# A change to a kernel

A Trainium2 kernel in raw Bass. Each change is traced through the code before it is run; then its result is given, and at the end why.

## The inputs

From the reference program:

~~~python
D_MODEL = 1024
BATCH = 1
SEQ = 512
DEPTH = 1
EPS = 1e-6
NEG = -1e30
A_HEADS = 8
A_KV_HEADS = 2
A_HEAD_DIM = 64
WINDOW = 128
BLOCK = 128
N_BUCKETS = 32
MAX_DISTANCE = 128
B_HEADS = 8
Q_LORA = 384
KV_LORA = 256
NOPE_DIM = 64
ROPE_DIM = 32
V_DIM = 64
ROPE_THETA = 10000.0
A_WIDTH = A_HEADS * A_HEAD_DIM
B_WIDTH = B_HEADS * V_DIM
MIX_WIDTH = A_WIDTH + B_WIDTH
IN_SPLITS = (A_WIDTH, A_KV_HEADS * A_HEAD_DIM, A_KV_HEADS * A_HEAD_DIM, Q_LORA, KV_LORA, ROPE_DIM)
IN_WIDTH = sum(IN_SPLITS)
N_EXPERTS = 16
EXPERT_FF = 1024
CAPACITY_FACTOR = 2
GRID_W = 64
CTX_LEN = 256
N_MIXERS = 2
A_HEADS_2 = 4
A_DK = 128
A_DV = 256
N_DIR = 2
CHUNK = 64
D_FF = 2816
A_PROJ = 2 * A_HEADS_2 * A_DK + A_HEADS_2 * A_DV + D_MODEL + 2 * N_DIR * A_HEADS_2
N_A = sum(1 for i in range(DEPTH) if i % N_MIXERS == 0)
N_B = DEPTH - N_A
_drawn_inputs = setup_inputs
def setup_inputs(seed=0):
    out = dict(first_inputs(seed))
    for name, value in second_inputs(seed + 1).items():
        if name != "x":
            out[name + "_2"] = value
    return out
def setup_inputs(seed=0):
    import zlib
    import numpy as np
    out = dict(_drawn_inputs(seed))
    spreads = {}
    factors = {'a_sink': 8.0,
     'b_mod_2': 3.183,
     'g_mix_2': 3.853,
     'g_ffn_2': 5.35,
     'a_head_gain_2': 8.0,
     'f_b_conv_2': 8.0}
    for name, (base, spread) in spreads.items():
        noise = np.random.default_rng([zlib.crc32(name.encode()), seed]).standard_normal(out[name].shape)
        drawn = base * np.exp(spread * noise) if base else spread * noise
        out[name] = __import__('jax').numpy.asarray(drawn.astype(out[name].dtype))
    for name, factor in factors.items():
        out[name] = (out[name] * factor).astype(out[name].dtype)
    return out
~~~

## The kernel

This version passes the check below. Parts that the changes do not touch are left out, as marked.

~~~python
from contextlib import ExitStack
import math
import numpy as np
import concourse.bass as bass
from concourse import mybir
F32 = mybir.dt.float32
F32R = mybir.dt.float32r
ALU = mybir.AluOpType
ACT = mybir.ActivationFunctionType
AX = mybir.AxisListType
P = 128
S = 512
D = 1024
NT = S // P
KD = D // P
HALF = 512
# ... lines 17 to 22 left out
NEXP, CAP, PAIRS = 16, 64, 8
# ... lines 24 to 38 left out
XR = 24576
# ... lines 40 to 42 left out
QKV = 43136
# ... lines 44 to 89 left out
    def inc(self, name, key=0, by=1):
        shared = SEM_OF.get(name, name)
        self.count[shared] = self.count.get(shared, 0) + by
        self.here[name, key] = self.count[shared]
        return self.sem(name), by
    def at(self, name, key=0):
        return self.sem(name), self.value(name, key)
# ... lines 97 to 122 left out
def program(nc, I, out, known):
# ... lines 124 to 128 left out
    with ctx:
        M = Marks(nc, ctx, known)
        inc, at = M.inc, M.at
        base = -(-nc.sbuf_base // 32) * 32
        SB = ctx.enter_context(nc.sbuf_tensor("sb", [P, WORDS], F32))
# ... lines 134 to 142 left out
        PS = ctx.enter_context(nc.psum_tensor("ps", [P, 8 * HALF], F32))
        def sb(off, *shape):
            n = int(np.prod(shape))
            v = SB[:, off:off + n]
            if len(shape) == 2:
                return v.rearrange("p (a b) -> p a b", a=shape[0])
            if len(shape) == 3:
                return v.rearrange("p (a b c) -> p a b c", a=shape[0], b=shape[1])
            return v
        def view(v, *shape):
            return v.rearrange("p (a b) -> p a b", a=shape[0])
        def bank(b, n=HALF):
# ... lines 155 to 169 left out
        ssq, rs = small(16), small(16)
# ... lines 171 to 202 left out
        x_res = sb(XR, NT, D)
# ... lines 204 to 279 left out
        gfin = sb(QKV + 2048, D)
# ... lines 281 to 323 left out
        hF_lo, hF_x = ([place(f"r_f{n}{k}", (QKV + 3072 + k * S, Z + 4096 + (k - 2) * S, MODROW + (k - 5) * S)[(k >= 2) + (k >= 5)],
# ... lines 325 to 331 left out
        def scatter_bank(i, n):
            return (4, 5, 6, 7, 0, 3, 4, 5)[n] if i == PAIRS - 1 else 4 + n % 2
# ... lines 334 to 336 left out
        def _(pe):
            owner = {}
            turn = [0]
            def claim(b, *freed_by):
                for m in owner.get(b, ()):
                    pe.wait_ge(*at(*m))
                owner[b] = freed_by
                return b
            def nb(key, *freed_by, banks=8):
                b = turn[0] % banks
                turn[0] += 1
                bank_of[key] = claim(b, *freed_by)
# ... lines 349 to 355 left out
            claim(0, ("cols0", 0))
            pe.transpose(bank(0, 8), vrow[0:8, 0, :], ident[0:8, 0:8]).then_inc(*inc("pe_ln1"))
            for t in range(NT):
                pe.wait_ge(*at(f"x_in{t}"))
                half, odd = divmod(t, 2)
                for k in range(KD):
                    b = 4 * half + k // 2
                    if not odd and k % 2 == 0:
                        claim(b, ("xT_l", (half, k)), ("xT_l", (half, k + 1)))
                    tr = pe.transpose(bank(b)[:, (k % 2) * 256 + odd * P:(k % 2) * 256 + (odd + 1) * P],
                                      x_res[:, t, k * P:(k + 1) * P], ident)
                    if odd:
                        tr.then_inc(*inc("pe_xT", (half, k)))
            def keep_busy(b, count):
                for _ in range(count):
                    pe.matmul(bank(b), ident, x_res[:, 0, 0:HALF], start=True, stop=True)
            claim(0, ("xT_l", (0, 0)), ("xT_l", (0, 1)))
            pe.wait_ge(*at("xT_l", (0, 0)))
            pe.wait_ge(*at("xT_l", (0, 1)))
            keep_busy(0, 6)
            for half in range(2):
# ... lines 377 to 379 left out
                for k in range(KD):
# ... lines 381 to 385 left out
                    if half == 0 and k == 2:
                        claim(7, ("cols", 0))
                        pe.wait_ge(*at("vec1_in", "last"))
                        pe.transpose(bank(7, P), vrow[:, 0, :], ident).then_inc(*inc("pe_vec"))
                        claim(6, ("bvec", 0))
# ... lines 391 to 393 left out
                    for i in range(6):
# ... lines 395 to 397 left out
                        tok, col = slice(t * P, (t + 1) * P), slice(c * ZCH, (c + 1) * ZCH)
# ... lines 399 to 419 left out
            def a_scores(b):
                n, g = divmod(b, 2)
                lo, hi = keys(n)
                for i in range(4):
                    h = 4 * g + i
                    x = nb(("As", b, i), ("As", (b, i)), banks=5)
                    r = slice(64 * (h % 2), 64 * (h % 2) + 64)
# ... lines 427 to 440 left out
            for r in range(3):
                claim(5 + r, ("modrow", r))
# ... lines 443 to 499 left out
            def b_scores(u):
# ... lines 501 to 506 left out
                c = slice(n * P, (n + 1) * P)
# ... lines 508 to 518 left out
            def out_squares(i):
                x = claim(7, ("rO1", i))
# ... lines 521 to 603 left out
            for t in range(NT):
# ... lines 605 to 610 left out
                if t == 1:
                    claim(7, ("lgm", 0))
# ... lines 613 to 621 left out
            keep_busy(x, 1)
# ... lines 623 to 626 left out
            def gather(i):
                pe.wait_ge(*at("x_onehot", i))
                for hf in range(2):
                    claim(6 + hf, ("x_xe_" + "da"[hf], i))
# ... lines 631 to 638 left out
                claim(5, ("x_gcol", i))
# ... lines 640 to 642 left out
            def turn_xe(i):
                pe.wait_ge(*at("x_xe_d", i))
                pe.wait_ge(*at("x_xe_a", i))
                for j in range(2):
                    claim(6 + j, ("x_xT_" + "da"[j], i))
# ... lines 648 to 651 left out
            def turn_act(i, e):
                claim(3, ("x_aT", (i, e)))
                pe.wait_ge(*at("x_act", (i, e)))
                for fb in range(4):
                    c, odd = divmod(fb, 2)
                    tr = pe.transpose(bank(3)[:, fb * P:(fb + 1) * P], act[:, 256 * c + odd:256 * (c + 1):2], ident)
                tr.then_inc(*inc("x_pe_aT", (i, e)))
            def scatter(i, n):
                t, hf = divmod(n, 2)
                if n == 0:
                    pe.wait_ge(*at("x_GT", i))
                if n < 2:
                    pe.wait_ge(*at("x_yhi", (i, n)))
                    pe.wait_ge(*at("x_ylo", (i, n)))
                b = claim(scatter_bank(i, n), ("x_add", (i, n)))
                pe.matmul(bank(b), GT[:, t * P:(t + 1) * P], yehi[:, hf * HALF:(hf + 1) * HALF], start=True, stop=False)
                pe.matmul(bank(b), GT[:, t * P:(t + 1) * P], yelo[:, hf * HALF:(hf + 1) * HALF],
                          start=False, stop=True).then_inc(*inc("x_pe_sc", (i, n)))
            def weights(i, n, b, lhsT, adds=None):
                for ch in range(4):
                    c = 24 * i + 4 * n + ch
                    pe.wait_ge(*at(f"w_slot{c % RINGN}", c))
                    for kk in range(2):
# ... lines 675 to 688 left out
            for i in range(PAIRS):
                pe.wait_ge(*at("x_xT_d", i))
                pe.wait_ge(*at("x_xT_a", i))
                weights(i, 0, claim(0, ("x_sil", (i, 0))), tokens(0))
                weights(i, 1, claim(1, ("x_act", (i, 0))), tokens(0), adds=0)
                weights(i, 2, claim(2, ("x_sil", (i, 1))), tokens(1), adds=4)
                turn_act(i, 0)
                claim(4, ("x_GT", i))
                pe.wait_ge(*at("x_selcur", i))
                pe.matmul(bank(4), selcur, posr, start=True, stop=True).then_inc(*inc("x_pe_posb", i))
                weights(i, 3, claim(0, ("x_act", (i, 1))), tokens(1))
                if i + 1 < PAIRS:
                    gather(i + 1)
                pe.wait_ge(*at("x_aT", (i, 0)))
                weights(i, 4, claim(1, ("x_ye_a", (i, 0)), ("x_ye_d", (i, 0))), hidden(0))
                turn_act(i, 1)
                if i + 1 < PAIRS:
# ... lines 706 to 714 stand in the diff
            con = hcT_hi, hcT_lo, CTXN
            def gate_rows(hi, lo, n, name, rounded, rests):
                x = nb(name, (name, 0))
                for k in range(KD):
                    pe.wait_ge(*at(rounded, k))
# ... lines 720 to 736 left out
            def m_bcast(h, d):
                claim(6, ("cb", (h, d)))
                claim(7, ("cb", (h, d)))
# ... lines 740 to 745 left out
            for m_, (kind, j) in enumerate(PROJ):
                pe.wait_ge(*(at("plo", m_) if m_ else at("plo0")))
                w_h, w_l = view(p_hi(m_), KD), view(p_lo(m_), KD)
                if kind in "kq":
                    for (hi, lo, n), name in ((lat, kind + "l"), (con, "kc"))[0:2 if kind == "k" else 1]:
                        if m_ == 0 and name == "kc":
                            gate_rows(*con, "gc", "hcT_h", ("hcT_l", "hcT_l"))
                        for h in (2 * j, 2 * j + 1):
                            c = slice(h % 2 * P, (h % 2 + 1) * P)
# ... lines 755 to 758 left out
                    continue
                for tt in range(NCT if (kind, j) in (("v", 0), ("v", 1)) else 0, 6 if kind == "v" else NT):
                    x = nb((kind, j, tt), ("v_" + "da"[tt % 2], (j, tt)) if kind == "v" else ("osig", (j, tt)))
                    (hi, lo, n), t = (lat, tt) if kind == "o" else (con, tt) if tt < 2 else (lat, tt - 2)
                    for k in range(KD):
                        c = slice(t * P, (t + 1) * P)
# ... lines 765 to 778 left out
            def m_scores(u):
                h, n = divmod(u, 4)
                b = 2 * (u % 2)
                claim(b, ("Mw", u))
                claim(b + 1, ("Mw", u))
                pe.matmul(PS[:, b * HALF + 256:(b + 1) * HALF], qTm[:, h, n * P:(n + 1) * P], kTm[:, h, 0:CTXN], start=True, stop=True)
                pe.matmul(bank(b + 1), qTm[:, h, n * P:(n + 1) * P], kTm[:, h, CTXN:ALLN], start=True, stop=True).then_inc(*inc("pe_Ms", u))
            def m_values(u):
                h = u // 4
                x = 6 + u % 2
                claim(x, ("ym", u))
# ... lines 790 to 803 left out
            for u in range(16):
# ... lines 805 to 809 left out
                claim(4, ("ptM_a", u))
                claim(5, ("ptM_d", u))
# ... lines 812 to 835 left out
            for t in range(NT):
                x, c = bank_of["w2", 0, t], slice(t * P, (t + 1) * P)
# ... lines 838 to 842 left out
            for t in range(NT):
                x, c = bank_of["w2", 0, t], slice(t * P, (t + 1) * P)
# ... lines 845 to 847 left out
            for hf in (1,):
                pe.wait_ge(*at("w2lo", (hf, 1)))
                w_h, w_l = view(wo2_hi[hf], KD), view(wo2_lo[hf], KD)
                for t in range(NT):
                    x = nb(("w2", hf, t), ("x2", (hf, t)))
                    for k in range(KD):
                        c = slice(t * P, (t + 1) * P)
# ... lines 855 to 863 left out
            def down(q, t):
                j = PIECES[q][1]
                hi, lo = view(w_hi(q), 4), view(w_lo(q), 4)
                for hf in range(2):
                    if j in (0, 3):
                        nb(("dn", j // 3, t, hf), ("x3", (j // 3, t, hf)))
# ... lines 870 to 878 left out
            for q, (kind, j) in enumerate(PIECES):
                if (kind, j) == ("down", 5):
                    continue
                pe.wait_ge(*at("wlo", (q, 1)))
                if kind == "up":
                    hi, lo = view(w_hi(q), KD), view(w_lo(q), KD)
                    for f in (2 * j, 2 * j + 1):
                        for i, freed in enumerate(("cv", "gm")):
                            x = nb((("gate", "val")[i], f), (freed, f))
                            c = slice(256 * i + (f % 2) * P, 256 * i + (f % 2 + 1) * P)
# ... lines 889 to 906 left out
        def rotate(eng, buf, x1, x2, tabs, shape, name, key):
# ... lines 908 to 914 left out
            return eng.tensor_tensor(x2, tt[2], tt[3], ALU.add)
        @block.scalar
        def _(eng):
# ... lines 918 to 939 left out
            def x_square(t):
# ... lines 941 to 943 left out
                act_(junk, x_res[:, t, :], ACT.Square, accum_out=ssq[:, t:t + 1]).then_inc(*inc("ssq1", t))
# ... lines 945 to 966 left out
            act_(rs[:, 0:4], rs[:, 0:4], ACT.Sqrt).then_inc(*inc("rs1s"))
            eng.wait_ge(*at("rs1"))
            for t in range(NT):
                eng.wait_ge(*at("pe_z", (t, 1)))
                b = bank(bank_of["z", t, 1])
                copy(zqk[:, t, ZCH:QKW], b[:, 0:QKW - ZCH], scale=rs[:, t:t + 1])
                copy(zr[:, t, 0:2 * ZCH - QKW], b[:, QKW - ZCH:ZCH], scale=rs[:, t:t + 1]).then_inc(*inc("z_a", (t, 1)))
# ... lines 974 to 977 left out
                act_(zsq[:, t, :], zqk[:, t, :], ACT.Square, scale=AD ** -0.5).then_inc(*inc("zsqA", t))
                eng.wait_ge(*at("stA_e", t))
                act_(st[:, t, 0:10], st[:, t, 0:10], ACT.Sqrt).then_inc(*inc("stA_s", t))
# ... lines 981 to 983 left out
                act_(junk[:, 0:CQ], zr[:, t, 128:512], ACT.Square, scale=CQ ** -0.5, accum_out=st[:, t, 10:11])
                act_(junk[:, CQ:CQ + CKV], zr[:, t, 512:768], ACT.Square, scale=CKV ** -0.5, accum_out=st[:, t, 11:12])
                act_(junk[:, 640:672], zr[:, t, 768:800], ACT.Square, scale=ROPE ** -0.5,
                     accum_out=st[:, t, 12:13]).then_inc(*inc("zsqC", t))
                eng.wait_ge(*at("stC_e", t))
                act_(st[:, t, 10:13], st[:, t, 10:13], ACT.Sqrt).then_inc(*inc("stC_s", t))
# ... lines 990 to 1001 left out
            def a_exp(b):
                eng.wait_ge(*at("negA", b))
                for i in range(4):
                    x = 4 * b + i
                    t_ = pA[:, 4 * (b % 2) + i, 0:a_width(b)]
                    act_(t_, t_, ACT.Exp, bias=negA[:, x:x + 1], accum_out=sumA[:, x:x + 1]).then_inc(*inc("Ae", (b, i)))
# ... lines 1008 to 1010 left out
            for b in range(8):
# ... lines 1012 to 1023 left out
                act_(sqA[:, n % 2, 2 * g:2 * g + 2, :], bank(bank_of["Ao", b], 256).rearrange("p (a q) -> p a q", a=2),
                     ACT.Square).then_inc(*inc("sqA", b))
# ... lines 1026 to 1033 left out
            for t in range(NT):
                s_ = sqB[t % 2]
# ... lines 1036 to 1041 left out
                act_(s_[:, 0:768], qb[:, t, :], ACT.Square).then_inc(*inc("sqBq", t))
# ... lines 1043 to 1048 left out
                act_(s_[:, 768:1280].rearrange("p (h w) -> p h w", w=NOPE),
                     kb[:, t, :].rearrange("p (h w) -> p h w", w=BW)[:, :, 0:NOPE], ACT.Square).then_inc(*inc("sqBk", t))
                eng.wait_ge(*at("st2e", t))
                act_(st2[:, :, t, :], st2[:, :, t, :], ACT.Sqrt).then_inc(*inc("st2s", t))
# ... lines 1053 to 1059 left out
            def b_exp(u):
# ... lines 1061 to 1063 left out
                act_(pB[u % 4], bank(bank_of["Bs", u]), ACT.Exp, bias=negB[:, u:u + 1],
                     accum_out=sumB[:, u:u + 1]).then_inc(*inc("Be", u))
            def b_out(g):
# ... lines 1067 to 1069 left out
                act_(sqG[:, g % 2, :] if g >= 2 else sumO[:, 1, 256 * g:256 * g + 256], bank(bank_of["Bo", g], 256),
                     ACT.Square).then_inc(*inc("sqG", g))
# ... lines 1072 to 1095 left out
            act_(rO, rO, ACT.Sqrt).then_inc(*inc("rO2"))
# ... lines 1097 to 1102 left out
            for t in range(NT):
# ... lines 1104 to 1111 left out
                if t == 1:
                    eng.wait_ge(*at("rsce"))
                    act_(rs[:, 12:14], rs[:, 12:14], ACT.Sqrt).then_inc(*inc("rscs"))
                for hf in range(2):
                    eng.wait_ge(*at("x1", (t, 1, hf)))
                    act_(junk2[:, hf * HALF:(hf + 1) * HALF], x_res[:, t, hf * HALF:(hf + 1) * HALF], ACT.Square,
                         accum_out=ssq[:, 4 + 2 * t + hf:5 + 2 * t + hf]).then_inc(*inc("ssq2", (t, hf)))
                eng.wait_ge(*at("rs2e", t))
                act_(rs[:, 4 + t:5 + t], rs[:, 4 + t:5 + t], ACT.Sqrt).then_inc(*inc("rs2s", t))
                if t == 0:
                    eng.wait_ge(*at("xc_in"))
                    for tt in range(NCT):
                        if tt:
                            eng.wait_ge(*at("ssqc", tt - 1))
                        act_(sb(SLOT_AT[7], D), xc[tt], ACT.Square, accum_out=ssq[:, 12 + tt:13 + tt]).then_inc(*inc("ssqc", tt))
                if t == 1:
                    eng.wait_ge(*at("rsc"))
                    for tt in range(NCT):
                        copy(xc[tt], xc[tt], scale=rs[:, 12 + tt:13 + tt]).then_inc(*inc("xc", tt))
# ... lines 1131 to 1150 left out
            for i in range(PAIRS):
# ... lines 1152 to 1157 left out
                copy(actT[0], bank(3).rearrange("p (k q) -> p k q", k=4)).then_inc(*inc("x_aT", (i, 0)))
                if i + 1 < PAIRS:
                    x_rows(i + 1)
                eng.wait_ge(*at("x_pe_aT", (i, 1)))
                copy(actT[1], bank(3).rearrange("p (k q) -> p k q", k=4)).then_inc(*inc("x_aT", (i, 1)))
                y_rows(i, 0)
                if i + 1 < PAIRS:
# ... lines 1165 to 1167 left out
                for hf, done in enumerate(("x_ye_a", "x_ye_d")):
                    s_ = slice(hf * HALF, (hf + 1) * HALF)
                    eng.wait_ge(*at(done, (i, 1)))
                    copy(yehi[:, s_], ye[:, s_], scale=gcol[:, i % 2:i % 2 + 1]).then_inc(*inc("x_yhi", (i, hf)))
            def round_proj(n):
                eng.wait_ge(*at(f"proj{n % 3}", n))
                if n >= 3:
# ... lines 1175 to 1180 stand in the diff
                    eng.wait_ge(*at("ssq3", t - 1))
                act_(sb(T16, D), x_res[:, t, :], ACT.Square, accum_out=ssq[:, 8 + t:9 + t]).then_inc(*inc("ssq3", t))
            def root(t):
                eng.wait_ge(*at("rs3e", t))
                act_(rs[:, 8 + t:9 + t], rs[:, 8 + t:9 + t], ACT.Sqrt).then_inc(*inc("rs3s", t))
            for t in range(3):
                squares(t)
            root(0)
            root(1)
            squares(3)
            root(2)
            root(3)
# ... lines 1193 to 1199 stand in the diff
            for k in range(KD):
                if k % 4 == 1:
                    eng.wait_ge(*at("pe_hT", k))
                    copy(hT_x[k], bank(bank_of["hT", k]), scale=gs1[:, k:k + 1], bias=mc[:, 0, k:k + 1]).then_inc(*inc("hT_a", k))
                    eng.wait_ge(*at("hT_a", k))
# ... lines 1205 to 1207 left out
            round_proj(1)
# ... lines 1209 to 1232 left out
            for n, (kind, j) in enumerate(PROJ):
                if n + 2 < len(PROJ):
                    round_proj(n + 2)
# ... lines 1236 to 1268 left out
            def m_y(u):
# ... lines 1270 to 1274 left out
                act_(sb(QKV + 7936, 256), b, ACT.Square, scale=MDV ** -0.5, accum_out=ssq[:, 4 * n + h:4 * n + h + 1])
# ... lines 1276 to 1295 left out
            def round_w2(i, half):
                eng.wait_ge(*at(f"w2_in{i}"))
                c = slice(half * 2048, (half + 1) * 2048)
                copy(wo2_hi[i][:, c], wo2_raw[i][:, c]).then_inc(*inc("w2hi", (i, half)))
            eng.wait_ge(*at("rsAe"))
            act_(rsv[:, :, 0:3], rsv[:, :, 0:3], ACT.Sqrt).then_inc(*inc("rsAs"))
# ... lines 1302 to 1307 left out
            act_(rsv[:, :, 3:4], rsv[:, :, 3:4], ACT.Sqrt).then_inc(*inc("rsMs"))
# ... lines 1309 to 1313 left out
            def round_piece(q):
# ... lines 1315 to 1318 left out
                for half in range(2):
                    if PIECES[q] == ("down", 5) and half:
                        continue
# ... lines 1322 to 1325 left out
            for t in range(NT):
                eng.wait_ge(*at("x2", (1, t)))
                act_(sb(Z + 4096, D), x_res[:, t, :], ACT.Square, accum_out=ssq[:, t:t + 1]).then_inc(*inc("ssq4", t))
                eng.wait_ge(*at("rs4e", t))
                act_(rs[:, t:t + 1], rs[:, t:t + 1], ACT.Sqrt).then_inc(*inc("rs4s", t))
# ... lines 1331 to 1333 left out
            for q, (kind, j) in enumerate(PIECES):
# ... lines 1335 to 1338 left out
                for f in (2 * j, 2 * j + 1) if kind == "up" else ():
                    if f == GROUP:
                        eng.wait_ge(*at("x3", (0, 3, 1)))
                    if f >= 3:
                        eng.wait_ge(*at("gl_lo", f - 3))
                    eng.wait_ge(*at("pe_up", (f, 0)))
                    copy(conv[:, f % 3, :], bank(bank_of["gate", f]), scale=col2[:, C_CONV + NF + f:C_CONV + NF + f + 1],
                         bias=col2[:, C_BCONV + f:C_BCONV + f + 1]).then_inc(*inc("cv1", f))
                    eng.wait_ge(*at("cv", f))
                    act_(conv[:, f % 3, :], conv[:, f % 3, :], ACT.Silu).then_inc(*inc("cs", f))
# ... lines 1349 to 1354 stand in the diff
                eng.wait_ge(*at("rs5e", t))
                act_(rs[:, 8 + t:9 + t], rs[:, 8 + t:9 + t], ACT.Sqrt).then_inc(*inc("rs5s", t))
        @block.vector
        def _(eng):
            ve = nc.vector
            def mean_eps(o, i_, n):
                return ve.tensor_scalar(o, i_, 1.0 / n, EPS, ALU.mult, ALU.add)
# ... lines 1362 to 1366 left out
            def x_rest(half, ks):
                for k in ks:
                    eng.wait_ge(*at("xT_h", (half, k | 1)))
                    c = slice(half * 256, (half + 1) * 256)
# ... lines 1371 to 1380 left out
            for k in range(1, KD):
                w_rest(k)
                if k == 3:
# ... lines 1384 to 1386 left out
                    ve.tensor_tensor(bvec[0:AH, :], bank(6)[0:AH, :], outside[0:AH, :], ALU.add).then_inc(*inc("bvec"))
            eng.wait_ge(*at("ssq1", 3))
            mean_eps(rs[:, 0:4], ssq[:, 0:4], D).then_inc(*inc("rs1e"))
            eng.wait_ge(*at("rs1s"))
            ve.reciprocal(rs[:, 0:4], rs[:, 0:4]).then_inc(*inc("rs1"))
            eng.wait_ge(*at("rs1"))
            for t in range(NT):
# ... lines 1394 to 1407 left out
                ve.tensor_scalar(zqk[:, t, 0:ZCH], bank(bank_of["z", t, 0], ZCH), rs[:, t:t + 1], None, ALU.mult).then_inc(*inc("z_d", (t, 0)))
                eng.wait_ge(*at("zsqA", t))
                ve.tensor_reduce(st[:, t, 0:10], zsq[:, t, :].rearrange("p (h d) -> p h d", d=AD), AX.X, ALU.add).then_inc(*inc("stA", t))
                eng.wait_ge(*at("stA", t))
                ve.tensor_scalar(st[:, t, 0:10], st[:, t, 0:10], EPS, None, ALU.add).then_inc(*inc("stA_e", t))
                eng.wait_ge(*at("stA_s", t))
                ve.reciprocal(st[:, t, 0:10], st[:, t, 0:10]).then_inc(*inc("stA_r", t))
# ... lines 1415 to 1418 left out
                ve.tensor_scalar(zr[:, t, 2 * ZCH - QKW:ZR], bank(bank_of["z", t, 2], ZCH), rs[:, t:t + 1], None, ALU.mult).then_inc(*inc("z_d", (t, 2)))
                eng.wait_ge(*at("zsqC", t))
                ve.tensor_scalar(st[:, t, 10:13], st[:, t, 10:13], EPS, None, ALU.add).then_inc(*inc("stC_e", t))
                eng.wait_ge(*at("stC_s", t))
                ve.reciprocal(st[:, t, 10:13], st[:, t, 10:13]).then_inc(*inc("stC_r", t))
# ... lines 1424 to 1432 left out
            def a_soft1(b):
# ... lines 1434 to 1438 left out
                for i in range(4):
                    x = 4 * b + i
                    eng.wait_ge(*at("pe_As", (b, i)))
                    ve.tensor_tensor_reduce(pA[:, 4 * (b % 2) + i, 0:w], bank(bank_of["As", b, i], w),
                                            bias[:, 4 * g + i, lo * P:lo * P + w], 1.0, -3.0e38, ALU.add, ALU.max,
                                            mxA[:, x:x + 1]).then_inc(*inc("As", (b, i)))
                eng.wait_ge(*at("As", (b, 3)))
                x = slice(4 * b, 4 * b + 4)
                ve.scalar_tensor_tensor(negA[:, x], mxA[:, x], -1.0, nsink[:, 4 * g:4 * g + 4], ALU.mult, ALU.min).then_inc(*inc("negA", b))
                eng.wait_ge(*at("negA", b))
                ve.tensor_tensor(esA[:, x], sink[:, 4 * g:4 * g + 4], negA[:, x], ALU.add).then_inc(*inc("esA0", b))
            def sum_a(n):
                eng.wait_ge(*at("sqA", 2 * n + 1))
                ve.tensor_reduce(sumO[:, 0, n * P:(n + 1) * P], sqA[:, n % 2, :, :].rearrange("p k q -> p q k"), AX.X,
                                 ALU.add).then_inc(*inc("sumA", n))
            eng.wait_ge(*at("bias_in"))
            a_soft1(0)
            for b in range(8):
# ... lines 1457 to 1459 left out
                x = slice(4 * b, 4 * b + 4)
                eng.wait_ge(*at("Aes", b))
                ve.tensor_tensor(esA[:, x], esA[:, x], sumA[:, x], ALU.add).then_inc(*inc("Aden", b))
                eng.wait_ge(*at("Aden", b))
                ve.reciprocal(esA[:, x], esA[:, x]).then_inc(*inc("Arec", b))
# ... lines 1465 to 1478 left out
            for t in range(NT):
                s_ = sqB[t % 2]
# ... lines 1481 to 1483 left out
                v = s_[:, 0:768].rearrange("p (h w) -> p h w", w=BW)
                ve.tensor_reduce(st2[:, 0, t, :], v[:, :, 0:NOPE], AX.X, ALU.add)
                ve.tensor_reduce(st2[:, 2, t, :], v[:, :, NOPE:BW], AX.X, ALU.add)
# ... lines 1487 to 1491 left out
                ve.tensor_reduce(st2[:, 1, t, :], s_[:, 768:1280].rearrange("p (h w) -> p h w", w=NOPE), AX.X, ALU.add).then_inc(*inc("st2r", t))
                eng.wait_ge(*at("st2r", t))
                mean_eps(st2[:, 0:2, t, :], st2[:, 0:2, t, :], NOPE)
                mean_eps(st2[:, 2, t, :], st2[:, 2, t, :], ROPE).then_inc(*inc("st2e", t))
                eng.wait_ge(*at("st2s", t))
                ve.reciprocal(st2[:, :, t, :], st2[:, :, t, :]).then_inc(*inc("st2i", t))
# ... lines 1498 to 1505 left out
            def mod_cols():
                for r in range(3):
                    eng.wait_ge(*at("pe_mc", r))
                    src = bank(bank_of["mc", r]).rearrange("p (q j w) -> p j q w", q=4, j=4)
                    for v in range(2):
                        a = ve.tensor_tensor(mc[:, v, 16 * r:16 * r + 16].rearrange("p (j q) -> p j q", j=4), src[:, :, :, v],
                                             col1[:, C_BMOD + 16 * r:C_BMOD + 16 * r + 16].rearrange("p (j q) -> p j q", j=4), ALU.add)
                    a.then_inc(*inc("mc", r))
                eng.wait_ge(*at("mc", 2))
                for o, sc, g in ((gs1, mc[:, 0, 8:16], C_GMIX), (gsc, mc[:, 1, 8:16], C_GMIX), (gs2, mc[:, 0, 32:40], C_GFFN)):
                    a = ve.scalar_tensor_tensor(o, sc, 1.0, col1[:, g:g + 8], ALU.add, ALU.mult)
# ... lines 1517 to 1526 left out
            def sum_b(g):
# ... lines 1528 to 1531 left out
                ve.tensor_tensor(o, o, sqG[:, g % 2, :], ALU.add).then_inc(*inc("sumG", g))
# ... lines 1533 to 1536 left out
            for u in range(32):
                eng.wait_ge(*at("Be", u))
                ve.reciprocal(sumB[:, u:u + 1], sumB[:, u:u + 1]).then_inc(*inc("Brec", u))
# ... lines 1540 to 1549 left out
                if u == 7:
                    eng.wait_ge(*at("pe_on", 0))
                    mean_eps(rO[:, 0:4], bank(7, 4), HALF).then_inc(*inc("rO1", 0))
# ... lines 1553 to 1555 left out
            mean_eps(rO[:, 4:8], bank(7, 4), HALF).then_inc(*inc("rO1", 1))
            eng.wait_ge(*at("rO2"))
            ve.reciprocal(rO, rO).then_inc(*inc("rO3"))
# ... lines 1559 to 1570 left out
            for t in range(NT):
                c = slice(4 + t, 5 + t)
                for part in range(2):
                    for hf in range(2):
                        o = x_res[:, t, hf * HALF:(hf + 1) * HALF]
# ... lines 1576 to 1578 left out
                        ve.scalar_tensor_tensor(o, bank(bank_of["wo", t, part, hf]), rO[:, 4 * part + t:4 * part + t + 1], o,
                                                ALU.mult, ALU.add).then_inc(*inc("x1", (t, part, hf)))
                        if part and hf == 0:
                            eng.wait_ge(*at("ssq2", (t, 0)))
                            mean_eps(rs[:, c], ssq[:, 4 + 2 * t:5 + 2 * t], D).then_inc(*inc("rs2h", t))
# ... lines 1584 to 1586 left out
                    if t == 1 and not part:
                        eng.wait_ge(*at("ssqc", NCT - 1))
                        mean_eps(rs[:, 12:14], ssq[:, 12:14], D).then_inc(*inc("rsce"))
                    if t == 1 and part:
                        eng.wait_ge(*at("rscs"))
                        ve.reciprocal(rs[:, 12:14], rs[:, 12:14]).then_inc(*inc("rsc"))
                eng.wait_ge(*at("rs2h", t))
                eng.wait_ge(*at("ssq2", (t, 1)))
                ve.scalar_tensor_tensor(rs[:, c], ssq[:, 5 + 2 * t:6 + 2 * t], 1.0 / D, rs[:, c], ALU.mult, ALU.add).then_inc(*inc("rs2e", t))
                eng.wait_ge(*at("rs2s", t))
                ve.reciprocal(rs[:, c], rs[:, c]).then_inc(*inc("rs2", t))
                eng.wait_ge(*at("rs2", t))
                for hf in range(2):
                    s_ = slice(hf * HALF, (hf + 1) * HALF)
                    ve.scalar_tensor_tensor(h2[:, t, s_], x_res[:, t, s_], rs[:, c], g2row[:, s_], ALU.mult, ALU.mult).then_inc(*inc("h2", (t, hf)))
# ... lines 1602 to 1608 left out
            ve.tensor_reduce(sm4[:, 4:8], tmp64, AX.X, ALU.add).then_inc(*inc("lgs"))
            eng.wait_ge(*at("lgs"))
            ve.reciprocal(sm4[:, 4:8], sm4[:, 4:8]).then_inc(*inc("lgr"))
# ... lines 1612 to 1624 left out
            ve.tensor_tensor_scan(scan16, ones[0:16, 0:1].broadcast_to([16, S]), sel, 0.0, ALU.mult, ALU.add).then_inc(*inc("slots"))
# ... lines 1626 to 1660 left out
            def add_rows(i, n):
                t, hf = divmod(n, 2)
                o = x_res[:, t, hf * HALF:(hf + 1) * HALF]
                eng.wait_ge(*at("x_pe_sc", (i, n)))
                ve.tensor_tensor(o, o, bank(scatter_bank(i, n)), ALU.add).then_inc(*inc("x_add", (i, n)))
# ... lines 1666 to 1668 left out
            for i in range(PAIRS):
# ... lines 1670 to 1678 left out
                if i + 1 < PAIRS:
                    choose(i + 1)
                act_rows(i, 1)
                if i + 1 < PAIRS:
                    x_rows(i + 1)
                y_rows(i, 0)
                if i + 1 < PAIRS:
                    x_cols(i + 1)
                y_rows(i, 1)
                for hf in range(2):
                    s_ = slice(hf * HALF, (hf + 1) * HALF)
                    eng.wait_ge(*at("x_yhi", (i, hf)))
                    ve.scalar_tensor_tensor(yelo[:, s_], ye[:, s_], gcol[:, i % 2:i % 2 + 1], yehi[:, s_].bitcast(F32),
# ... lines 1692 to 1696 left out
            def rs3_mean(t):
                eng.wait_ge(*at("ssq3", t))
                mean_eps(rs[:, 8 + t:9 + t], ssq[:, 8 + t:9 + t], D).then_inc(*inc("rs3e", t))
            def xn_rows(t):
                eng.wait_ge(*at("rs3s", t))
                ve.reciprocal(rs[:, 8 + t:9 + t], rs[:, 8 + t:9 + t]).then_inc(*inc("rs3", t))
                eng.wait_ge(*at("rs3", t))
                n = HALF if t >= 2 else D
                ve.tensor_scalar(xn[:, t, 0:n], x_res[:, t, 0:n], rs[:, 8 + t:9 + t], None, ALU.mult).then_inc(*inc("xs", t))
            def rest_of_proj(n):
                eng.wait_ge(*at("phi", n))
# ... lines 1708 to 1715 stand in the diff
            xn_rows(1)
            rs3_mean(3)
            xn_rows(2)
            xn_rows(3)
            rest_of_wg()
            for k in range(KD):
                if k % 4 != 1:
                    eng.wait_ge(*at("pe_hT", k))
                    ve.tensor_scalar(hT_x[k], bank(bank_of["hT", k]), gs1[:, k:k + 1], mc[:, 0, k:k + 1], ALU.mult, ALU.add).then_inc(*inc("hT", k))
# ... lines 1725 to 1730 left out
            def add_gate_bias(name, lo, n):
                eng.wait_ge(*at("pe_" + name))
                x = bank_of[name] * HALF
                for q in range(4):
# ... lines 1735 to 1737 left out
                    a = ve.tensor_scalar(dst, src[:, ::-1] if d else src, col2[32 * q:32 * q + 4, C_BG:C_BG + 1], None, ALU.add)
# ... lines 1739 to 1750 left out
            ve.tensor_tensor_scan(BC, one_row, LF, 0.0, ALU.mult, ALU.add).then_inc(*inc("bc"))
# ... lines 1752 to 1757 left out
            ve.tensor_tensor(BC, BC, TM, ALU.add).then_inc(*inc("bm"))
# ... lines 1759 to 1784 left out
            def m_weights(u):
                h, n = divmod(u, 4)
                b = 2 * (u % 2)
                s_ = PS[:, b * HALF + 256:(b + 2) * HALF]
# ... lines 1789 to 1794 left out
                ve.tensor_tensor_reduce(f[:, 0:L], f[:, 0:L], s_[:, 0:L], 1.0, 0.0, ALU.mult, ALU.add, dM[:, 0:1])
                eng.wait_ge(*at("Db", u))
                ve.tensor_tensor_reduce(w_[:, 0:CTXN], w_[:, 0:CTXN], s_[:, 0:CTXN], 1.0, 0.0, ALU.mult, ALU.add, dM[:, 1:2])
                ve.tensor_tensor_reduce(w_[:, lo:ALLN], w_[:, lo:ALLN], s_[:, lo:ALLN], 1.0, 0.0, ALU.mult, ALU.add, dM[:, 2:3]).then_inc(*inc("Mw", u))
                eng.wait_ge(*at("Mw", u))
                ve.tensor_tensor(dM[:, 1:2], dM[:, 1:2], dM[:, 2:3], ALU.add).then_inc(*inc("Mw1", u))
# ... lines 1801 to 1806 left out
                ve.reciprocal(rM[:, 2 * u:2 * u + 2], rM[:, 2 * u:2 * u + 2]).then_inc(*inc("Mr", u))
            m_weights(0)
            m_weights(1)
            for u in range(16):
# ... lines 1811 to 1816 left out
                ve.scalar_tensor_tensor(m_[:, 0:CTXN], w_[:, 0:CTXN], r, m_[:, 0:CTXN], ALU.mult, ALU.add)
                ve.scalar_tensor_tensor(m_[:, lo:lo + P], w_[:, lo:lo + P], r, m_[:, lo:lo + P], ALU.mult, ALU.add).then_inc(*inc("Mp_d", u))
                if u < 14:
                    m_weights(u + 2)
                if u == 14:
                    eng.wait_ge(*at("ym", 11))
                    ve.tensor_scalar(rsv[:, :, 0:3], ssq.rearrange("p (n h) -> p n h", h=MH)[:, :, 0:3], EPS, None, ALU.add).then_inc(*inc("rsAe"))
# ... lines 1824 to 1827 left out
            def rest_of_w2(i):
                for half in range(2):
                    c = slice(half * 2048, (half + 1) * 2048)
                    eng.wait_ge(*at("w2hi", (i, half)))
                    ve.tensor_tensor(wo2_lo[i][:, c], wo2_raw[i][:, c], wo2_hi[i][:, c].bitcast(F32), ALU.subtract).then_inc(*inc("w2lo", (i, half)))
            def normalise(hs, key):
                for h in hs:
                    for t in range(NT):
                        v = ym[:, t, h * MDV:(h + 1) * MDV]
                        a = ve.scalar_tensor_tensor(v, v, rs[:, 4 * t + h:4 * t + h + 1], osig[:, t, h * MDV:(h + 1) * MDV], ALU.mult, ALU.mult)
                a.then_inc(*inc("yn", key))
            eng.wait_ge(*at("rsAs"))
            ve.reciprocal(rsv[:, :, 0:3], rsv[:, :, 0:3]).then_inc(*inc("rsA"))
# ... lines 1841 to 1843 left out
            ve.tensor_scalar(rsv[:, :, 3:4], ssq.rearrange("p (n h) -> p n h", h=MH)[:, :, 3:4], EPS, None, ALU.add).then_inc(*inc("rsMe"))
            eng.wait_ge(*at("rsMs"))
            ve.reciprocal(rsv[:, :, 3:4], rsv[:, :, 3:4]).then_inc(*inc("rsM"))
# ... lines 1847 to 1854 left out
            def rest_of_piece(q):
                for half in range(2):
                    if PIECES[q] == ("down", 5) and half:
                        continue
# ... lines 1859 to 1862 left out
            def gated_add(src, g, t, hf, name, key):
# ... lines 1864 to 1866 left out
                c = slice(hf * HALF, (hf + 1) * HALF)
                ve.tensor_tensor(conv[:, hf, :], src, ga_b[:, g, c], ALU.mult).then_inc(*inc(name + "m", key))
                eng.wait_ge(*at(name + "m", key))
                return ve.tensor_tensor(x_res[:, t, c], x_res[:, t, c], conv[:, hf, :], ALU.add)
            def row_scale(name, c):
                eng.wait_ge(*at("ssq" + name[2], name_key[0]))
                mean_eps(rs[:, c], ssq[:, c], D).then_inc(*inc(name + "e", name_key[0]))
                eng.wait_ge(*at(name + "s", name_key[0]))
                ve.reciprocal(rs[:, c], rs[:, c]).then_inc(*inc(name, name_key[0]))
# ... lines 1876 to 1879 left out
            for hf in range(2):
                for t in range(NT):
                    eng.wait_ge(*at("pe_w2", (hf, t)))
                    gated_add(bank(bank_of["w2", hf, t]), 0, t, hf, "x2", (hf, t)).then_inc(*inc("x2", (hf, t)))
                    if hf == 1:
                        name_key[0] = t
                        row_scale("rs4", slice(t, t + 1))
                        ve.tensor_scalar(xs[:, t, :], x_res[:, t, :], rs[:, t:t + 1], None, ALU.mult).then_inc(*inc("xf", t))
            eng.wait_ge(*at("x2", (1, 3)))
            for k in range(KD):
                eng.wait_ge(*at("pe_hF", k))
                ve.tensor_scalar(hF_x[k], bank(bank_of["hF", k]), gs2[:, k:k + 1], mc[:, 0, 24 + k:25 + k],
                                 ALU.mult, ALU.add).then_inc(*inc("hF_d", k))
# ... lines 1893 to 1897 left out
            for q, (kind, j) in enumerate(PIECES):
                if q + 1 < len(PIECES):
                    rest_of_piece(q + 1)
                for f in (2 * j, 2 * j + 1) if kind == "up" else ():
                    g, c = bank(bank_of["gate", f]), conv[:, f % 3, :]
                    eng.wait_ge(*at("cv1", f))
                    ve.scalar_tensor_tensor(c[:, GRID:S], g[:, 0:S - GRID], col2[:, C_CONV + f:C_CONV + f + 1], c[:, GRID:S],
                                            ALU.mult, ALU.add).then_inc(*inc("cv0", f))
                    eng.wait_ge(*at("cv0", f))
                    ve.scalar_tensor_tensor(c[:, 0:S - GRID], g[:, GRID:S], col2[:, C_CONV + 2 * NF + f:C_CONV + 2 * NF + f + 1],
                                            c[:, 0:S - GRID], ALU.mult, ALU.add).then_inc(*inc("cv", f))
# ... lines 1909 to 1911 left out
                if (kind, j) in (("down", 2), ("down", 5)):
                    group = j // 3
                    if group:
                        eng.wait_ge(*at("gfin_in"))
                    for t in range(NT):
# ... lines 1917 to 1923 stand in the diff
        @block.gpsimd
        def _(eng):
            eng.memset(vrow.rearrange("p a b -> p (a b)"), 1.0).then_inc(*inc("vrow0"))
            eng.wait_ge(*at("vrow0"))
            v2 = vrow[:, 1, :]
            def rows(dst, r, name, n):
# ... lines 1930 to 1946 left out
            for r, j4, i in GATE_AT:
                row = modrow[32 * j4:32 * j4 + 1, r, :]
                a = eng.tensor_tensor(row, row, bmrow[32 * j4:32 * j4 + 1, r - 1, :], ALU.add)
# ... lines 1950 to 1986 left out
        def _(sp):
            sp.dma_start(SB[:, PERS:PERS + P + CAP + 1 + 128], I["const_a"]).then_inc(*inc("const_in", 0, 16))
            xv = I["x"].rearrange("a (t p) d -> p (a t) d", p=P)
            for t in range(NT):
                sp.dma_start(x_res[:, t, :], xv[:, t, :]).then_inc(*inc(f"x_in{t}", 0, 16))
            wv = I["w_in"].rearrange("a (k p) n -> p (a k) n", p=P)
            for j in range(5):
                k = slice(W_PART[j], W_PART[j + 1])
# ... lines 1995 to 2022 left out
            sp.dma_start(x_res, xv).then_inc(*inc("x_again", 0, 16))
# ... lines 2024 to 2090 left out
            sp.wait_ge(*at("gate_out"))
            sp.wait_ge(*at("ptM_d", 15))
            for g in range(2):
                sp.dma_start(ga_b[:, g, :], gate_dram[g:g + 1, :].broadcast_to([P, D])).then_inc(*inc("ga_in", 0, 16))
            sp.dma_start(gfin, I["g_final_2"].rearrange("(a n) -> a n", a=1).broadcast_to([P, D])).then_inc(*inc("gfin_in", 0, 16))
# ... lines 2096 to 2104 stand in the diff
        "w_kvb", "b_qn_g", "b_qr_g", "b_kn_g", "b_kr_g", "out_a_g", "out_b_g", "w_o", "ln2_g", "w_router", "w_gate",
        "w_up", "w_down", "c_2", "ctx_2", "c_ctx_2", "w_mod_2", "b_mod_2", "g_mix_2", "g_ffn_2", "a_w_in_2",
        "a_b_gate_2", "a_head_gain_2", "a_w_out_2", "f_w_up_2", "f_w_conv_2", "f_b_conv_2", "f_w_down_2", "g_final_2"]
def kernel(**inputs):
    import concourse.bacc as bacc
# ... lines 2110 to 2120 left out
~~~

## The check

Each version is built for the chip and then run in the instruction-level simulator with its race detector on. The run must end, and the outputs must be finite and agree with the reference within bounds. A version can fail by a data race, a semaphore race, a deadlock, NaN or inf, wrong values, a read of memory that it has not written, or a refusal by the build. The simulator fills memory that was never written with NaN and refuses most reads of bytes that still belong to an earlier tile.

## Change 1, to the kernel above

~~~diff
--- before.py
+++ after.py
@@ -706,9 +706,10 @@
                     turn_xe(i + 1)
                 pe.wait_ge(*at("x_aT", (i, 1)))
                 weights(i, 5, claim(2, ("x_ye_a", (i, 1)), ("x_ye_d", (i, 1))), hidden(1))
+            claim(3, ("x_aT", (PAIRS - 1, 1)))
+            keep_busy(3, 2)
             for n in range(8):
                 scatter(PAIRS - 1, n)
-            claim(3, ("x_aT", (PAIRS - 1, 1)))
             keep_busy(3, 3)
             turn[0] = 0
             lat = hT_hi, hT_lo, S
@@ -1175,6 +1176,7 @@
                     eng.wait_ge(*at(*proj_end(n - 3)))
                 copy(p_hi(n), p_raw(n)).then_inc(*inc("phi", n))
             act_(rs[:, 15:16], ones[:, 0:1], ACT.Sqrt)
+            round_proj(0)
             def squares(t):
                 eng.wait_ge(*at("x_add", (PAIRS - 1, 2 * t + 1)))
                 if t:
@@ -1193,7 +1195,6 @@
             for t in (2, 3):
                 eng.wait_ge(*at("rs3", t))
                 copy(xn[:, t, HALF:D], x_res[:, t, HALF:D], scale=rs[:, 8 + t:9 + t]).then_inc(*inc("xn_a", t))
-            round_proj(0)
             eng.wait_ge(*at("wg_in"))
             eng.wait_ge(*at("wg0"))
             copy(wg_hi.rearrange("p k (q c) -> p k q c", c=32)[:, :, :, 0:4], wg.rearrange("p k (q c) -> p k q c", c=4)).then_inc(*inc("wg_hi"))
@@ -1349,6 +1350,14 @@
                     eng.wait_ge(*at("gm", f))
                     copy(g_hi(f), conv[:, f % 3, :]).then_inc(*inc("gh", f))
             for t in range(NT):
+                if t == NT - 1:
+                    eng.wait_ge(*at("x3", (1, t, 0)))
+                    act_(sb(QKV + 6144, HALF), x_res[:, t, 0:HALF], ACT.Square, accum_out=ssq[:, 12:13]).then_inc(*inc("ssq5", "half"))
+                    eng.wait_ge(*at("x3", (1, t, 1)))
+                    act_(sb(QKV + 6144 + HALF, HALF), x_res[:, t, HALF:D], ACT.Square, accum_out=ssq[:, 13:14]).then_inc(*inc("ssq5", t))
+                    eng.wait_ge(*at("rs5e", t))
+                    act_(rs[:, 8 + t:9 + t], rs[:, 8 + t:9 + t], ACT.Sqrt).then_inc(*inc("rs5s", t))
+                    continue
                 eng.wait_ge(*at("x3", (1, t, 1)))
                 act_(sb(QKV + 6144, D), x_res[:, t, :], ACT.Square,
                      accum_out=ssq[:, 8 + t:9 + t]).then_inc(*inc("ssq5", t))
@@ -1708,8 +1717,7 @@
                 ve.tensor_tensor(p_lo(n), p_raw(n), p_hi(n).bitcast(F32), ALU.subtract).then_inc(*inc("plo", n))
             for n in range(8):
                 add_rows(PAIRS - 1, n)
-                if n == 5:
-                    rs3_mean(0)
+            rs3_mean(0)
             rs3_mean(1)
             xn_rows(0)
             rs3_mean(2)
@@ -1917,7 +1925,20 @@
                         for hf in range(2):
                             eng.wait_ge(*at("pe_dn", (j, t, hf)))
                             gated_add(bank(bank_of["dn", group, t, hf]), 1, t, hf, "x3", (group, t, hf)).then_inc(*inc("x3", (group, t, hf)))
-                        if group:
+                        if group and t == NT - 1:
+                            c = slice(8 + t, 9 + t)
+                            eng.wait_ge(*at("ssq5", "half"))
+                            mean_eps(rs[:, c], ssq[:, 12:13], D).then_inc(*inc("rs5e", "half"))
+                            eng.wait_ge(*at("rs5e", "half"))
+                            eng.wait_ge(*at("ssq5", t))
+                            ve.scalar_tensor_tensor(rs[:, c], ssq[:, 13:14], 1.0 / D, rs[:, c], ALU.mult, ALU.add).then_inc(*inc("rs5e", t))
+                            eng.wait_ge(*at("rs5s", t))
+                            ve.reciprocal(rs[:, c], rs[:, c]).then_inc(*inc("rs5", t))
+                            eng.wait_ge(*at("rs5", t))
+                            for hf in range(2):
+                                s_ = slice(hf * HALF, (hf + 1) * HALF)
+                                ve.scalar_tensor_tensor(x_res[:, t, s_], x_res[:, t, s_], rs[:, c], gfin[:, s_], ALU.mult, ALU.mult).then_inc(*inc("fin", (t, hf)))
+                        elif group:
                             name_key[0] = t
                             row_scale("rs5", slice(8 + t, 9 + t))
                             ve.scalar_tensor_tensor(x_res[:, t, :], x_res[:, t, :], rs[:, 8 + t:9 + t], gfin, ALU.mult, ALU.mult).then_inc(*inc("fin", t))
@@ -2096,9 +2117,13 @@
             for n in range(9, 8 + len(PIECES)):
                 piece(n)
             ov = out.rearrange("a (t p) d -> p (a t) d", p=P)
-            for t in range(NT):
+            for t in range(NT - 1):
                 sp.wait_ge(*at("fin", t))
                 sp.dma_start(ov[:, t, :], x_res[:, t, :]).then_inc(*inc("out", 0, 16))
+            for hf in range(2):
+                s_ = slice(hf * HALF, (hf + 1) * HALF)
+                sp.wait_ge(*at("fin", (NT - 1, hf)))
+                sp.dma_start(ov[:, NT - 1, s_], x_res[:, NT - 1, s_]).then_inc(*inc("out", 0, 16))
             sp.wait_ge(*at("out"))
         return M.result()
 _INS = ["x", "rel_bias", "ln1_g", "w_in", "a_q_norm_g", "a_k_norm_g", "a_sink", "cq_norm_g", "w_qb", "ckv_norm_g",
~~~

### Trace

1. The hunks in order.
- PE, pair tail: `claim(3, ("x_aT", (PAIRS - 1, 1)))` moves from after the last scatter loop to before it, followed by a new `keep_busy(3, 2)`. The old `keep_busy(3, 3)` stays after the loop. Touches bank 3, `ident`, `x_res[:, 0, 0:512]`.
- Scalar: `round_proj(0)` moves from after the `xn` copies to before the four `squares`. Touches `p_raw(0)`, `p_hi(0)`, semaphores `proj0`, `phi`.
- Scalar tail: for t = 3 the square is split into halves, into `ssq[:, 12:13]` and `ssq[:, 13:14]`, with keys `("ssq5", "half")` and `("ssq5", 3)`.
- Vector: `rs3_mean(0)` moves from after `add_rows(7, 5)` to after `add_rows(7, 7)`.
- Vector tail: for t = 3, a two-part mean in `rs[:, 11:12]` and two half-width final products with keys `("fin", (3, hf))`.
- SP: the last output tile goes out as two DMAs of 512 columns.

2. New `keep_busy(3, 2)`: is bank 3 free there? The previous owner comes from `turn_act(i, e)`, which does `claim(3, ("x_aT", (i, e)))`, lastly with (7, 1). The moved claim therefore waits for `x_aT` (7, 1), which Scalar raises on `copy(actT[1], bank(3)...)`. The reader of the transposes is finished before the two matmuls write, so the bank is free at that point.

3. Is its moving operand `x_res[:, 0, 0:512]` stable? Its writers on Vector are `add_rows(i, 0)`. For i = 6, scatters 0 and 2 of that pair both use bank 4 (`4 + n % 2`), and the claim for scatter (6, 2) waits for `x_add` (6, 0). PE has therefore waited for that add. For i = 7, the add waits on `x_pe_sc` (7, 0), raised by a PE matmul issued after the two warming matmuls. The Trainium skill, in its TensorE page, states that MATMULs start and complete in program order, so the read is over before the add starts. Shapes are legal: a 128x128 stationary and 512 fp32 columns, one bank.

4. The scatter loop with pair 7, run by hand with banks `(4, 5, 6, 7, 0, 3, 4, 5)`:
- n = 0: bank 4, last claimed in pair 7 by `claim(4, ("x_GT", i))`; owner becomes `x_add` (7, 0).
- n = 1: bank 5, owner `x_add` (7, 1).
- n = 2, 3, 4: banks 6, 7, 0, owners `x_add` (7, 2), (7, 3), (7, 4).
- n = 5: bank 3. The claim waits again for `x_aT` (7, 1), already met; owner becomes `x_add` (7, 5).
- n = 6: bank 4, waits for `x_add` (7, 0).
- n = 7: bank 5, waits for `x_add` (7, 1).

5. Next on PE comes `keep_busy(3, 3)`. It contains only `pe.matmul(bank(b), ident, x_res[:, 0, 0:HALF], start=True, stop=True)`; it makes no claim and no wait. Does something order it after the reader of bank 3? The reader is Vector's `add_rows(7, 5)`: `ve.tensor_tensor(o, o, bank(scatter_bank(i, n)), ALU.add)`, with `scatter_bank(7, 5)` = 3. In the earlier version `claim(3, ...)` stood right between the loop and this call, found the owner `("x_add", (7, 5))`, and waited for it. That wait has gone away with the line.

6. Could another PE wait imply `x_add` (7, 5)? The latest `x_add` wait on PE is (7, 1), at n = 7. The waits for `x_GT`, `x_yhi` and `x_ylo` occur at n < 2, before scatter 5 is issued. Vector runs adds in the order 0 to 7, so (7, 1) done says nothing about (7, 5). Between the loop and `keep_busy(3, 3)` the diff shows no line. The claim at n = 5 guards only what stood in the bank before the scatter.

7. What then happens: scatter (7, 5) leaves its result in bank 3. PE issues two scatters more, n = 6 after add 0 and n = 7 after add 1, then three matmuls into all 512 columns of bank 3. Vector still has adds 2, 3, 4 before add 5. The write and the read of bank 3 have no order. The skill's PSUM page describes TensorE write and VectorE read of the same bank and quadrant as a collision, and it asks for semaphore guarding by bank. If PE is first, add 5 receives token tile 0's x instead of the expert sum, so values are wrong as well.

8. The moving operand of this trailing call: `x_res[:, 0, 0:512]` is written by add (7, 0), which PE waited for at n = 6. That side is closed.

9. `round_proj(0)` earlier: it waits for `proj0`, and copies to `p_hi(0)`. Which bytes `p_hi(0)` and `p_raw(0)` occupy, and what the SP load waits for, is left out; no claim is made on them. On Scalar the `squares` still wait only for `x_add`, and the `xn` copies for `rs3`.

10. `rs3_mean(0)` later: Scalar's `root(0)` waits for `rs3e` 0, after `squares(0..2)`, which need adds up to 5. Vector runs adds 0 to 7, then waits for `ssq3` 0. No cycle. Its write of `rs[:, 8:9]` still precedes `root(0)` by that wait.

11. Final tile, Scalar: the first square waits for `x3` (1, 3, 0), reading columns 0:512 while Vector may write 512:1024; these are disjoint. Scratch at QKV + 6144 was last written at t = 2, whose `ssq5` Vector consumed before `rs5e` 2, on which Scalar waited. Both `ssq` columns are written before they are read: the mean waits for key `"half"`, the second part for key 3.

12. Final tile, Vector: `rs5e` is raised with `"half"` and then with t; Scalar waits for the key t, the higher count, so the square root follows the second part. `rs5` is waited before both products. The products write `x_res` after both squares, since `rs5e` 3 needs both. SP waits for `("fin", (3, 0))` and `("fin", (3, 1))` before its DMAs, and for all `out` increments at the end. Clean in the printed lines.

13. Weighing: the tail split, the moved mean and the early warming matmuls hold. The moved claim leaves `keep_busy(3, 3)` writing bank 3 with no order against `add_rows(7, 5)` reading it. This missing order exists on every schedule, so a race detector should meet it before any comparison of outputs. The forecast is a data race on PSUM bank 3.

Verdict before the run: it fails with a data race (chance of passing: 3 in 100).

### Result

The version failed with a data race.

~~~text
PsumBankConflict: PSUM bank conflict (core 0): DVE READ(ps) and the earlier PE WRITE(ps) both use PSUM bank 3, partitions 0-31, and nothing orders them: the earlier instruction is PE instruction #2436 and engine DVE is only synchronized with PE instructions through #2429.
Prior Instruction I-3597 :  PE Matmult out=[dt.float32@ps_set+1536:[[4096, 128], [1, 512]]] in=[dt.float32@sb_set+24576:[[53190, 128], [1, 512]], dt.float32@sb_set+28672:[[53190, 128], [1, 128]]] start_tensor_calc=True stop_tensor_calc=True tile_size=(128, 128) tile_position=(0, 0) 
Current Instruction I-10264 : DVE TensorTensor wait:S[pe_moe]>=318 out=[dt.float32@sb_set+27136:[[53190, 128], [1, 512]]] in=[dt.float32@sb_set+27136:[[53190, 128], [1, 512]], dt.float32@ps_set+1536:[[4096, 128], [1, 512]]] op=AluOpType.add  update:S[dve_moe]++1
~~~

## Trying a fix

Steps 5 to 7 found this. `ps_set+1536` is bank 3; PE #2436 is a matmul of `keep_busy(3, 3)`, and the DVE read at `sb_set+27136` (24576 + 2*1024 + 512) is `add_rows(7, 5)`. The repair must restore the `x_add` wait before that call, keeping the new early claim.

~~~diff
--- before.py
+++ after.py
@@ -711,4 +711,5 @@
             for n in range(8):
                 scatter(PAIRS - 1, n)
+            claim(3, ("x_aT", (PAIRS - 1, 1)))
             keep_busy(3, 3)
             turn[0] = 0
~~~

After the loop, bank 3's owner is `x_add` (7, 5), so the new claim waits for exactly the read in the message. It leaves an already met mark as owner, as the passing version did, and Vector needs nothing from the later matmuls, so no cycle arises. The counts stay the same. The remaining risk is the early `round_proj(0)`: the bytes of `p_hi(0)` are in left-out lines and may still be in use. That risk is moderate. Chance of passing: 82 in 100.

The patched version passed the check.

The run confirms that the reported conflict is gone and that no other fault shows in the check; the patched version was not run on a chip. The patch cures the fault: PE waits for `x_add` (7, 5), the order the starting kernel had. It gives up no part of the change, and the early `keep_busy(3, 2)` stays. The run did not test `round_proj(0)`, the moved mean or the split last tile alone, so none is proven by itself.

## Why change 1 failed

The deciding rule, that a bank's next writer must wait for its last reader, is carried by the code's `claim`. Before the change, the `claim` between the loop and `keep_busy(3, 3)` made PE wait for `add_rows(7, 5)`; the change moved it to where the owner was still `x_aT` (7, 1). The Trainium skill's PSUM page makes the rule real: a TensorE write and a VectorE read in one bank and quadrant at the same time raise `PSUM_COLLISION`, and the colliding read mostly gets wrong data.

The trace in hindsight. Steps 5 and 6 decided it, and they hold, as does the bank list of step 4. Step 3 assumed that the scatters of pair 6 are issued before the tail, in lines left out. Step 3 also names only `add_rows(i, 0)` as Vector's writers of `x_res[:, 0, 0:512]`; the `x1` products and `gated_add` write these columns too, in other phases. Step 9 left the bytes of `p_hi(0)` and `p_raw(0)` open. Its statement that the `squares` wait only for `x_add` is false: for t above 0, `squares(t)` also waits for `ssq3` of t - 1. Neither slip touches the fault. The patched version leaves `round_proj(0)`, the moved `rs3_mean(0)`, the early warming matmuls on bank 3 and the split last tile as they were, so the simulator accepts all four; that says nothing of a chip. No second fault showed.

To carry over. When a `claim` that waits on whatever owner the bank has at that moment is moved across code that re-claims the bank, list which owner it waited for before and after the move. Check that each unguarded write left behind, such as `keep_busy(3, 3)`, still follows the bank's last reader.
